# A change to a kernel

A Trainium2 kernel in Tile. Each change is traced through the code before it is run; then its result is given, and at the end why.

## The inputs

From the reference program:

~~~python
D_MODEL = 1024
BATCH = 1
SEQ = 256
DEPTH = 2
DEC_BATCH = 1
DEC_SEQ = 1024
PAST_LEN = 256
GRID_W = 64
N_EVEN = (DEPTH + 1) // 2
N_ODD = DEPTH // 2
A_WIDTH = D_MODEL // 2
A_HEADS = 4
A_HEAD_DIM = A_WIDTH // A_HEADS
A_HALF = A_HEAD_DIM // 2
B_WIDTH = D_MODEL - A_WIDTH
B_HEAD = 64
B_HEADS = B_WIDTH // B_HEAD
LORA_W = 64
LORA_A = 64
LORA_G = 128
IN_B = 3 * B_WIDTH + 2 * LORA_W + 2 * LORA_A + LORA_G
IN_EVEN = 3 * A_WIDTH + IN_B
C_GROUPS = 8
C_GROUP_DIM = D_MODEL // C_GROUPS
D_FF = 2816
ROPE_BASE = 10000.0
Q_BLOCK = 128
RMS_EPS = 1e-6
LNX_EPS = 64e-5
kernel_name = "hybrid_diffattn_rwkv7_fnet_prefix_step"
_drawn_inputs = setup_inputs
def setup_inputs(seed: int = 0) -> dict:
    key = jax.random.key(seed)
    ks = jax.random.split(key, 32)
    D = D_MODEL
    def nrm(k, shape, s):
        return jax.random.normal(k, shape, jnp.float32) * s
    return {
        "x_prompt": nrm(ks[0], (BATCH, SEQ, D), 1.0),
        "x_sample": nrm(ks[1], (DEC_BATCH, DEC_SEQ, D), 1.0),
        "cache_k": nrm(ks[2], (DEC_BATCH, N_EVEN, PAST_LEN, A_HEADS, A_HEAD_DIM), 1.0),
        "cache_v": nrm(ks[3], (DEC_BATCH, N_EVEN, PAST_LEN, A_HEADS, A_HEAD_DIM), 1.0),
        "state_wkv": nrm(ks[4], (DEC_BATCH, N_EVEN, 2, B_HEADS, B_HEAD, B_HEAD), 0.5),
        "c": nrm(ks[5], (DEC_BATCH, D), 1.0),
        "c_ctx": nrm(ks[6], (D,), 1.0),
        "w_ada": nrm(ks[7], (DEPTH, D, 6 * D), 0.5 * D ** -0.5),
        "b_ada": nrm(ks[8], (DEPTH, 6 * D), 0.02),
        "norm_gains": 1.0 + nrm(ks[9], (DEPTH, 4, D), 0.05),
        "w_in_even": nrm(ks[10], (N_EVEN, D, IN_EVEN), D ** -0.5),
        "w_out_even": nrm(ks[11], (N_EVEN, D, D), D ** -0.5),
        "diff_lambda": nrm(ks[12], (N_EVEN, 4, A_HALF), 0.1),
        "diff_subln": 1.0 + nrm(ks[13], (N_EVEN, A_HEAD_DIM), 0.05),
        "rwkv_shift_mu": jax.random.uniform(ks[14], (N_EVEN, 2, IN_B), jnp.float32, 0.0, 0.5),
        "rwkv_w0": jax.random.uniform(ks[15], (N_EVEN, 2, B_WIDTH), jnp.float32, -6.0, -1.0),
        "rwkv_w2": nrm(ks[16], (N_EVEN, 2, LORA_W, B_WIDTH), 0.1),
        "rwkv_a0": nrm(ks[17], (N_EVEN, 2, B_WIDTH), 0.1),
        "rwkv_a2": nrm(ks[18], (N_EVEN, 2, LORA_A, B_WIDTH), 0.1),
        "rwkv_g2": nrm(ks[19], (N_EVEN, LORA_G, B_WIDTH), LORA_G ** -0.5),
        "rwkv_kvec": jnp.array([0.85, 1.0, 0.0], jnp.float32)[None, :, None]
        + nrm(ks[20], (N_EVEN, 3, B_WIDTH), 0.1),
        "rwkv_lnx": jnp.array([1.0, 0.0], jnp.float32)[None, :, None]
        + nrm(ks[21], (N_EVEN, 2, B_WIDTH), 0.05),
        "w_out_odd": nrm(ks[22], (N_ODD, D, D), D ** -0.5),
        "w_ffn_in": nrm(ks[23], (DEPTH, D, 2 * D_FF), D ** -0.5),
        "ffn_conv": nrm(ks[24], (DEPTH, 3, D_FF), 3 ** -0.5),
        "ffn_conv_b": nrm(ks[25], (DEPTH, D_FF), 0.02),
        "w_ffn_out": nrm(ks[26], (DEPTH, D_FF, D), D_FF ** -0.5),
    }
def setup_inputs(seed=0):
    import zlib
    import numpy as np
    out = dict(_drawn_inputs(seed))
    spreads = {}
    factors = {'state_wkv': 172.436,
     'diff_lambda': 4.247,
     'diff_subln': 47.337,
     'ffn_conv_b': 7.766,
     'cache_k': 2.971,
     'rwkv_g2': 3.425,
     'rwkv_lnx': 4.596}
    for name, (base, spread) in spreads.items():
        noise = np.random.default_rng([zlib.crc32(name.encode()), seed]).standard_normal(out[name].shape)
        drawn = base * np.exp(spread * noise) if base else spread * noise
        out[name] = __import__('jax').numpy.asarray(drawn.astype(out[name].dtype))
    for name, factor in factors.items():
        out[name] = (out[name] * factor).astype(out[name].dtype)
    return out
~~~

## The kernel

This version passes the check below. Parts that the changes do not touch are left out, as marked.

~~~python
import math
from contextlib import ExitStack
import numpy as np
import concourse.bass as bass
import concourse.tile as tile
from concourse import mybir
from concourse._compat import with_exitstack
F32 = mybir.dt.float32
F32R = mybir.dt.float32r
AF = mybir.ActivationFunctionType
ALU = mybir.AluOpType
AX = mybir.AxisListType
PSUM = bass.MemoryType.PSUM
D = 1024
LS, LP = 1024, 256
T = LS + LP
# ... lines 17 to 24 left out
C = 64
QB = 6
NC_S, NC_P = LS // C, LP // C
# ... lines 28 to 30 left out
def host_tables():
# ... lines 32 to 51 left out
    inv = (f32(10000.0) ** (-np.arange(16, dtype=f32) / f32(16))).astype(f32)
    row = np.repeat(np.arange(rows, dtype=f32), 64)
    col = np.tile(np.arange(64, dtype=f32), rows)
    ang = np.concatenate([row[:, None] * inv, col[:, None] * inv], axis=-1).astype(f32)
# ... lines 56 to 58 left out
    t["rcos"] = cos[:, fr].T
    t["rsin"] = sin[:, fr].T * np.where(ch % 2 == 0, -1.0, 1.0)[:, None]
# ... lines 61 to 86 left out
def hybrid_step(ctx: ExitStack, tc: tile.TileContext, i: dict, o: dict):
    nc = tc.nc
    def pool(stack, name, bufs=1, space=None, side=None):
        kw = {"space": space} if space is not None else {}
        if side is not None:
# ... lines 92 to 94 left out
    x_d = [tc.dram_tile([T, D], F32, name=f"x_d{j}") for j in range(3)]
    wor_d = tc.dram_tile([8, 63, D], F32, name="wor_d")
    fb_d = tc.dram_tile([15, 128, T], F32, name="fb_d")
    q_d = tc.dram_tile([NH, 128, T], F32, name="q_d")
    k_d = tc.dram_tile([NH, 128, T], F32, name="k_d")
    v_d = tc.dram_tile([T, 512], F32, name="v_d")
    yab_d = tc.dram_tile([D, T], F32, name="yab_d")
# ... lines 102 to 110 left out
    def rsqrt(out, ss, scale, eps, pl, n, rows=128):
# ... lines 112 to 115 left out
        half = eps_c[:rows, 0:1].to_broadcast([rows, n]) if n > 1 else eps_c[:rows, 0:1]
# ... lines 117 to 146 left out
    def ada_steps(l, j, wp, pp, tag, nb, kn, wb, sb):
# ... lines 148 to 171 left out
        bc = lambda t: t.unsqueeze(1).to_broadcast([128, 2, 4])
# ... lines 173 to 177 left out
        if gi is not None:
# ... lines 179 to 198 left out
    def hparts(pl, n):
        return [[pl.tile([128, n], F32R, name=f"h{q}{k}_{n}") for q in "hl"] for k in range(KD)]
    def hpairs(sample, prompt):
        return [tuple(zip(*st)) for st in zip(sample, prompt)]
    def x_rows(src, t0, n):
        if src is None:
            return i["x_sample"][0, t0:t0 + n] if t0 < LS else i["x_prompt"][0, t0 - LS:t0 - LS + n]
        return src[t0:t0 + n]
    def norm_h(pl, tags, pp, tag, nb, src, chunks, hh, A, B):
        tx, tj, tt = tags
        nx = 0
        for t0, n in chunks:
# ... lines 211 to 224 left out
            for k in range(KD):
# ... lines 226 to 229 left out
                nc.scalar.activation(
                    hi, ps[:, :n], AF.Identity, bias=B[:, cnd, k:k + 1], scale=A[:, cnd, k:k + 1]
                )
                t = pl.tile([128, 512], F32, tag=tt[0], bufs=tt[1], name="nt")
                nc.vector.tensor_scalar(
                    out=t[:, :n], in0=ps[:, :n], scalar1=A[:, cnd, k:k + 1], scalar2=B[:, cnd, k:k + 1],
# ... lines 236 to 245 left out
    def norm_tile(pl, tt, pp, tag, nb, xs, t0, hh, A, B):
        cnd = 0 if t0 < LS else 1
        for k0 in range(0, KD, 4):
# ... lines 249 to 252 left out
            for e in range(4):
                k = k0 + e
                hi, lo = hcols(hh[k], 0, t0, 128), hcols(hh[k], 1, t0, 128)
                nc.scalar.activation(
                    hi, ps[:, e, :], AF.Identity, bias=B[:, cnd, k:k + 1], scale=A[:, cnd, k:k + 1]
                )
                nc.vector.tensor_scalar(
                    out=t[:, e, :], in0=ps[:, e, :], scalar1=A[:, cnd, k:k + 1], scalar2=B[:, cnd, k:k + 1],
# ... lines 261 to 282 left out
    with ExitStack() as st:
# ... lines 284 to 293 left out
        with ExitStack() as st2:
# ... lines 295 to 297 left out
            for _ in ada_blocks([(0, j) for j in (2, 3, 0, 1)], xp, pp, "t", 3, 2, 6, 2):
                pass
            A = mod_cols(0, 1)
            B = mod_cols(0, 0)
            norm_h(xp, ([("nx", 6)], ("njk", 1), ("nt", 2)), pp, "t", 3, None, CH, hh, A, B)
# ... lines 303 to 320 left out
        with ExitStack() as st2:
            wp = pool(st2, "wp")
            pp = pool(st2, "pp", space=PSUM)
            for cb in range(4):
# ... lines 325 to 334 left out
                if cb % 2 == 1:
                    for ti in range(T // 128):
# ... lines 337 to 352 left out
        with ExitStack() as st2:
# ... lines 354 to 362 left out
            def do_qk(h, dst, col):
                pss = proj_cm(pp, col + h * 128)
                x = wp.tile([128, T], F32, tag="qx", bufs=2, name="qx")
# ... lines 366 to 377 left out
                if dst is k_d:
# ... lines 379 to 386 left out
            def do_fb(ti):
                pss = proj_cm(pp, 1536 + ti * 128)
                fp = wp.tile([128, T + 4], F32, tag="fpad", bufs=2, name="fpad")
                nc.gpsimd.memset(fp[:, 0:1], 0.0)
                nc.gpsimd.memset(fp[:, LS + 1:LS + 3], 0.0)
                nc.gpsimd.memset(fp[:, T + 3:T + 4], 0.0)
# ... lines 393 to 395 left out
                f = wp.tile([128, T + 2], F32, tag="fsh", bufs=2, name="fsh")
                nc.vector.tensor_scalar(
                    out=f, in0=fp[:, 1:T + 3], scalar1=mc[:, ti:ti + 1], scalar2=None, op0=ALU.mult
                )
                nc.vector.scalar_tensor_tensor(
                    out=f, in0=fp[:, 0:T + 2], scalar=mu[:, 0, ti:ti + 1], in1=f, op0=ALU.mult, op1=ALU.add
                )
                nc.vector.scalar_tensor_tensor(
                    out=f, in0=fp[:, 2:T + 4], scalar=mu[:, 1, ti:ti + 1], in1=f, op0=ALU.mult, op1=ALU.add
# ... lines 405 to 410 left out
                nc.gpsimd.dma_start(out=fb_d[ti, :, LS:T], in_=f[:, LS + 2:T + 2])
# ... lines 412 to 428 left out
            def attn_tiles(h, ks, vt, nk, q0, nq):
                nch = [(n0, min(512, nk - n0)) for n0 in range(0, nk, 512)]
                nj = len(nch)
                for t0 in range(q0, q0 + nq, 128):
# ... lines 433 to 460 left out
                    b3 = lambda t: t.unsqueeze(2).to_broadcast([128, 2, nj])
# ... lines 462 to 482 left out
                    for kb in range(nk // 128):
                        nc.tensor.matmul(
                            pv, lhsT=wt[:, kb, :], rhs=vt[:, kb, :], start=(kb == 0), stop=(kb == nk // 128 - 1)
# ... lines 486 to 508 left out
            def attn_head(h):
                hs = slice(h * 128, (h + 1) * 128)
                ks = [at.tile([128, 1280], F32R, tag=f"ks{m}", name="ks") for m in range(2)]
                vt = at.tile([128, 10, 128], F32, tag="vt", name="av")
                key_stack(ks, h, 0, LS, 256)
                nc.sync.dma_start(
                    out=vt[:, 0:2, :], in_=i["cache_v"][0, 0, :, h, :].rearrange("(a p) d -> p a d", p=128)
                )
                nc.sync.dma_start(out=vt[:, 2:10, :], in_=v_d[0:LS, hs].rearrange("(a p) d -> p a d", p=128))
# ... lines 518 to 526 left out
                yield from attn_tiles(h, ks, vt, 1280, 0, LS)
                ks = [at.tile([128, 1280], F32R, tag=f"ks{m}", name="ksp") for m in range(2)]
                vt = at.tile([128, 10, 128], F32, tag="vt", name="avp")
                key_stack(ks, h, LS, LP, 0)
                nc.sync.dma_start(out=vt[:, 0:2, :], in_=v_d[LS:T, hs].rearrange("(a p) d -> p a d", p=128))
                yield from attn_tiles(h, ks, vt, 256, LS, LP)
# ... lines 533 to 539 left out
            for n, f in enumerate(todo):
                if n >= n0:
                    for _ in range((n + 1 - n0) * 40 // (len(todo) - n0) - (n - n0) * 40 // (len(todo) - n0)):
                        next(tiles)
                f()
            for _ in tiles:
                pass
    with ExitStack() as st:
        rc = pool(st, "rc")
        rw = pool(st, "rw")
        pp = pool(st, "pp2", space=PSUM)
        mk = [rc.tile([128, 128], F32, name=f"mk{d}") for d in range(2)]
        bones = rc.tile([128, 2], F32, name="bones")
        for t_, src in (
            (mk[0], i["mf"]), (mk[1], i["mb"]), (bones, i["bones"]),
        ):
            nc.gpsimd.dma_start(out=t_, in_=src)
        kv = rc.tile([128, 3, 4], F32, name="kv")
        wa0 = rc.tile([128, 2, 2, 4], F32, name="wa0")
        for j in range(3):
            nc.gpsimd.dma_start(out=kv[:, j, :], in_=i["rwkv_kvec"][0, j].rearrange("(k p) -> p k", p=128))
        for d in range(2):
            nc.gpsimd.dma_start(out=wa0[:, 0, d, :], in_=i["rwkv_w0"][0, d].rearrange("(k p) -> p k", p=128))
            nc.gpsimd.dma_start(out=wa0[:, 1, d, :], in_=i["rwkv_a0"][0, d].rearrange("(k p) -> p k", p=128))
        nc.vector.tensor_scalar(out=wa0, in0=wa0, scalar1=0.5, scalar2=None, op0=ALU.mult)
        kv1h = rc.tile([128, 2, 4], F32, name="kv1h")
        nc.vector.tensor_scalar(out=kv1h[:, 0, :], in0=kv[:, 1, :], scalar1=0.5, scalar2=None, op0=ALU.mult)
        nc.vector.tensor_scalar(
            out=kv1h[:, 1, :], in0=kv[:, 1, :], scalar1=-0.5, scalar2=1.0, op0=ALU.mult, op1=ALU.add
        )
        bonk = rc.tile([128, 4, 2], F32, name="bonk")
        for p in range(4):
            nc.vector.tensor_scalar(out=bonk[:, p, :], in0=bones, scalar1=kv[:, 2, p:p + 1], scalar2=None, op0=ALU.mult)
        cmask = rc.tile([128, 256], F32, name="cmask")
        nc.gpsimd.memset(cmask, 1.0)
        nc.gpsimd.memset(cmask.rearrange("p (c s) -> p c s", s=C)[:, :, 0:1], 0.0)
        sbd = [[rc.tile([128, 128], F32, name=f"sbd{d}{j}") for j in range(4)] for d in range(2)]
        for d in range(2):
            for j in range(4):
                nc.gpsimd.memset(sbd[d][j], 0.0)
        bds = [rc.tile([128, 4, 2, 128], F32, name=f"bd{j}") for j in range(2)]
        tzs = [[rc.tile([128, 4, 2, 64], F32, name=f"tz{d}{j}") for j in range(2)] for d in range(2)]
        for t_ in bds + tzs[0] + tzs[1]:
            nc.gpsimd.memset(t_, 0.0)
        nw = [0, 0, [0, 0]]
        ada = ada_blocks(
# ... lines 586 to 596 stand in the diff
        jobs.append([(p, LS) for p in range(4)])
        c3 = lambda t: t.rearrange("p (c s) -> p c s", s=C)
        fl = lambda t: t.rearrange("p a b -> p (a b)")
        def head_sums(src, wt, out, acc):
            ps = pp.tile([128, NTP, 2], F32, tag="g", bufs=2, name="hs_ps")
            for j in range(NTP):
                nc.tensor.matmul(ps[:, j, :], lhsT=src[:, j * 128:(j + 1) * 128], rhs=wt, start=True, stop=True)
            if acc is None:
                nc.vector.tensor_copy(out, ps)
            else:
                nc.vector.tensor_tensor(out=out, in0=ps, in1=acc, op=ALU.add)
        def flips(n, src):
            ps = pp.tile([128, 4, 128], F32, tag="g", bufs=2, name="fl_ps")
            for j in range(n):
                nc.tensor.transpose(ps[:, j, :], src(j), ident)
            return ps[:, 0:n, :]
        def lora(p, d, src, w, which, out):
            ps = pp.tile([128, NP], F32, tag="lo", bufs=LOB, name="lora_ps")
            nc.tensor.matmul(ps, lhsT=w[HS[d], which, :], rhs=src[HS[d], which, :], start=True, stop=True)
            nc.scalar.activation(out, ps, AF.Tanh, bias=wa0[:, which, d, p:p + 1], scale=0.5)
        def piece_prep(J, j):
            p, t0 = J["pcs"][j]
            j0 = NTP * j
            if J.get("wp") != p:
                J["wp"] = p
                J["w"] = rw.tile([128, 2, 128], F32, tag="w2", bufs=2, name="w2")
                for e, nm in enumerate(("rwkv_w2", "rwkv_a2")):
                    for d in range(2):
                        nc.sync.dma_start(out=J["w"][HS[d], e, :], in_=i[nm][0, d, :, p * 128:(p + 1) * 128])
            r = rw.tile([128, NP], F32, tag="r", bufs=4, name="r")
            k = rw.tile([128, NP], F32, tag="k", bufs=4, name="k")
            v = rw.tile([128, NP], F32, tag="tmp", bufs=2, name="v")
            nc.sync.dma_start(out=k, in_=fb_d[4 + p, :, t0:t0 + NP])
            nc.sync.dma_start(out=v, in_=fb_d[8 + p, :, t0:t0 + NP])
            nc.sync.dma_start(out=r, in_=fb_d[p, :, t0:t0 + NP])
            sq = rw.tile([128, NP], F32, tag="tmp", bufs=2, name="sq")
            nc.scalar.activation(sq, k, AF.Square, scale=kv[:, 0, p:p + 1])
            ss = rw.tile([128, NTP, 2], F32, tag="kk_ss", name="kk_ss")
            head_sums(sq, bones, ss, None)
            nc.scalar.copy(J["vt"][:, j0:j0 + NTP, :], flips(NTP, lambda e: v[:, e * 128:(e + 1) * 128]))
            rs = rw.tile([128, NTP, 2], F32, tag="kk_rs", name="kk_rs")
            rsqrt(fl(rs), fl(ss), 1.0, 1e-12, rw, 2 * NTP)
            rsx = rw.tile([128, NTP, 2, 64], F32, tag="tmp", bufs=2, name="rsx")
            nc.vector.tensor_scalar(
                out=rsx, in0=rs.unsqueeze(3).to_broadcast([128, NTP, 2, 64]), scalar1=0.5, scalar2=None, op0=ALU.mult
            )
            kkh = rw.tile([128, NP], F32, tag="kkh", bufs=4, name="kkh")
            nc.vector.scalar_tensor_tensor(
                out=kkh, in0=k, scalar=kv[:, 0, p:p + 1], in1=fl(flips(NTP, lambda e: fl(rsx[:, e]))),
# ... lines 646 to 648 left out
        def unit_values(J, d, j):
# ... lines 650 to 655 left out
            kr = U["kr"] = rw.tile([128, NCP, 2, C], F32, tag=f"kr{d}", bufs=QB, name="kr")
# ... lines 657 to 662 left out
            e1 = rw.tile([128, NCP, C + 1], F32, tag="e1", bufs=2, name="e1")
# ... lines 664 to 667 left out
            if d == 0:
                nc.gpsimd.memset(e1[:, :, 0:1], 1.0)
                nc.scalar.activation(e1[:, :, 1:C + 1], sc, AF.Exp, scale=-0.5 * KAPPA)
                nc.scalar.activation(c3(e2), sc, AF.Exp, scale=0.5 * KAPPA)
                ea, er, wc = e1[:, :, 0:C], e1[:, :, 1:C + 1], C
            else:
                nc.vector.tensor_scalar(
                    out=e1[:, :, 0:1], in0=sc[:, :, C - 1:C], scalar1=-1.0, scalar2=None, op0=ALU.mult
                )
                nc.vector.tensor_tensor(
                    out=e1[:, :, 1:C + 1], in0=sc, in1=sc[:, :, C - 1:C].to_broadcast([128, NCP, C]),
                    op=ALU.subtract,
                )
                nc.scalar.activation(c3(e2), e1[:, :, 0:C], AF.Exp, scale=-0.5 * KAPPA)
                nc.scalar.activation(e1, e1, AF.Exp, scale=0.5 * KAPPA)
                ea, er, wc = e1[:, :, 1:C + 1], e1[:, :, 0:C], 0
            nc.vector.tensor_copy(wcol, e1[:, :, wc:wc + 1])
            bk = rw.tile([128, NCP, 2, C], F32, tag="bkk", bufs=2, name="bk")
# ... lines 686 to 700 left out
            nc.gpsimd.tensor_tensor(
                out=bkw, in0=bk.rearrange("p c a s -> p c (a s)"), in1=wcol.to_broadcast([128, NCP, 128]), op=ALU.mult
# ... lines 703 to 709 left out
        def unit_products(J, d, j):
# ... lines 711 to 713 left out
            msk = mk[d].unsqueeze(1).to_broadcast([128, 4, 128])
            pss = [pp.tile([128, NCP, 128], F32, tag="g", bufs=2, name="G_ps") for _ in range(2)]
# ... lines 716 to 727 left out
            bon = J["bon"][:, NTP * j:NTP * (j + 1)]
            head_sums(ta, bonk[:, J["pcs"][j][0], :], bon, bon if j in J["seen"] else None)
# ... lines 730 to 733 left out
        def job_new(jn):
            J = dict(pcs=jobs[jn], P=jn == 4, u=[[None] * 4, [None] * 4], sh={}, seen=set())
            J["l"] = rw.tile([128, 32, 32], F32, tag="ix", name="il")
            J["vt"] = rw.tile([128, NT, 128], F32, tag="vt", bufs=2, name="vt")
            J["bon"] = rw.tile([128, NT, 2], F32, tag="bon", bufs=2, name="bon")
            if not J["P"]:
                J["si"] = rw.tile([64, 2, 2, 64], F32, tag="si", bufs=1, name="si")
                for d in range(2):
                    nc.sync.dma_start(
                        out=J["si"][:, d], in_=i["state_wkv"][0, 0, d, 2 * jn:2 * jn + 2].rearrange("h i j -> i h j")
                    )
            return J
        def job_prep(J):
            units = [(d, 3 - j if d and not J["P"] else j) for j in range(4) for d in range(2)]
            for n, (d, je) in enumerate(units):
                if n == 4:
                    unit_products(J, *units[3])
                    yield
                if je not in J["sh"]:
                    piece_prep(J, je)
                unit_values(J, d, je)
                yield
                if n not in (0, 4):
                    unit_products(J, *units[n - 1])
                    yield
            unit_products(J, *units[-1])
            yield
        def inverses(J):
            nn = rw.tile([128, 32, 32], F32, tag="nn", name="nn")
            nc.vector.transpose(nn[0:64].rearrange("p s t -> p t s"), J["l"][0:64])
            nc.vector.transpose(nn[64:128], J["l"][64:128])
            x = rw.tile([128, 32, 32], F32, tag="ix", name="x")
            xf = x.rearrange("p s t -> p (s t)")
            nc.gpsimd.memset(xf, 0.0)
            nc.gpsimd.memset(xf[:, 0:1024:33], 1.0)
            for kk in range(31):
                nt, ns = 31 - kk, kk + 1
                tm = rw.tile([128, 256], F32, tag="tm", name="tm")
                tmv = tm[:, 0:ns * nt].rearrange("p (s t) -> p s t", t=nt)
                nc.vector.tensor_tensor(
                    out=tmv, in0=nn[:, kk:kk + 1, kk + 1:32].to_broadcast([128, ns, nt]),
                    in1=x[:, 0:ns, kk:kk + 1].to_broadcast([128, ns, nt]), op=ALU.mult,
                )
                nc.vector.tensor_tensor(out=x[:, 0:ns, kk + 1:32], in0=x[:, 0:ns, kk + 1:32], in1=tmv, op=ALU.add)
                if kk % 4 == 3:
                    yield
            xn = rw.tile([128, 32, 32], F32, tag="nn", name="xn")
            xt = rw.tile([128, 32, 32], F32, tag="t2", name="xt")
            nc.vector.transpose(xt, x)
            nc.vector.transpose(xn, x.rearrange("p s t -> p t s"))
            nc.scalar.copy(xn[0:32], xt[64:96])
            yield
            savt = rw.tile([128, NT, 2, 128], F32, tag="sav", bufs=1, name="sav")
            nc.vector.tensor_copy(savt[64:128, :, 0, :], J["vt"][0:64])
            nc.scalar.copy(savt[64:128, :, 1, :], J["vt"][64:128])
            J["sav"] = savt.rearrange("p a b s -> p (a b) s")
            J["x"] = xn, xt
            yield
        def transforms(J):
            sav = J["sav"]
            xn, xt = J["x"]
            for j in range(4):
                for d in range(2):
                    je = 3 - j if d and not J["P"] else j
                    f0, s0 = 32 * d, 32 * (1 - d)
                    fr, sr = slice(f0, f0 + 32), slice(s0, s0 + 32)
                    src, tn = ((xt, xn), (xn, xn))[d]
                    g, gv = J["u"][d][je]["g"], J["u"][d][je]["gv"]
                    nw[2][d] = 1 - nw[2][d]
                    tz = tzs[d][nw[2][d]]
                    tv = tz.rearrange("p c h s -> p (c h) s")
                    n0, nn_ = 2 * NCP * je, 2 * NCP
                    for b in range(2):
                        bs, ls = slice(32 * b, 32 * b + 32), slice(64 * d + 32 * b, 64 * d + 32 * b + 32)
                        nc.scalar.copy(tv[bs, :, bs], src[ls, :, n0:n0 + nn_].rearrange("s t n -> s n t"))
                    ps = pp.tile([64, 2 * NCP, 32], F32, tag="g", bufs=2, name="mq_ps")
                    qs = rw.tile([64, 2 * NCP, 32], F32, tag="ob", bufs=2, name="mqs")
                    for n in range(nn_):
                        nc.tensor.matmul(ps[sr, n, :], lhsT=gv[fr, n, sr], rhs=tv[fr, n, fr], start=True, stop=True)
                    nc.scalar.copy(qs[sr], ps[sr])
                    ps = pp.tile([64, 2 * NCP, 32], F32, tag="g", bufs=2, name="ms_ps")
                    for n in range(nn_):
                        nc.tensor.matmul(ps[sr, n, :], lhsT=tn[sr, :, n0 + n], rhs=qs[sr, n, :], start=True, stop=True)
                    nc.scalar.copy(tv[sr, :, fr], ps[sr])
                    pv = pp.tile([64, NCP, 2, 64], F32, tag="g", bufs=2, name="gv_ps")
                    for c in range(NCP):
                        for h in range(2):
                            nc.tensor.matmul(
                                pv[:, c, h, :], lhsT=g[64:128, c, h, 0:64], rhs=sav[64:128, NCP * je + c, HS[h]],
                                start=True, stop=True,
                            )
                    for c in range(0, NCP, 2):
                        ps = pp.tile([64, 2, 2, 128], F32, tag="g", bufs=2, name="tb_ps")
                        for e in range(2):
                            for h in range(2):
                                nc.tensor.matmul(
                                    ps[:, e, h, :], lhsT=tz[:, c + e, h, :], rhs=g[:, c + e, h, 64:192],
                                    start=True, stop=True,
                                )
                        nc.scalar.copy(g[0:64, c:c + 2, :, 64:192], ps)
# ... lines 834 to 846 stand in the diff
                    [(4 * e + (j if d == 0 else 3 - j), e, j == 0, False)
                     for q in range(0, 4, 2) for j in range(4) for e in (q, q + 1)] for d in range(2)
                ]
            else:
                steps = [[(j if d == 0 else NCJ - 1 - j, 0, False, j == NCJ - 1) for j in range(NCJ)]
                         for d in range(2)]
            S, nxt = [{}, {}], [0, 0]
            unit = lambda d, c: (J["u"][d][c // NCP], c % NCP)
            def state(d):
                nxt[d] = (nxt[d] + 1) % 4
                return sbd[d][nxt[d]]
            if not J["P"]:
                for d in range(2):
                    ps = pp.tile([128, 64], F32, tag="g", bufs=2, name="si_ps")
                    nc.tensor.transpose(ps, J["si"][:, d].rearrange("i h j -> i (h j)"), ident[0:64, 0:64])
                    S[d][0] = state(d)
                    for h in HS:
# ... lines 864 to 869 stand in the diff
                    U, cl = unit(d, c)
                    if e % 2:
                        chs[d] = pp.tile([128, 192], F32, tag="g", bufs=2, name="ch")
                    else:
                        chs[d] = pp.tile([128, 192], F32, tag=f"ch{d}", name="ch")
                    if not zero:
                        nc.tensor.matmul(chs[d][0:64, 0:128], lhsT=U["kr"][:, cl, 0, :], rhs=S[d][e], start=True, stop=True)
                for d in range(2):
                    c, e, zero, last = steps[d][j]
                    U, cl = unit(d, c)
                    gu = U["g"][0:64, cl, :, 0:64]
                    su = sav[0:64, c, :].rearrange("p (h s) -> p h s", s=64)
                    if zero:
                        nc.vector.tensor_scalar(out=su, in0=gu, scalar1=-1.0, scalar2=None, op0=ALU.mult)
                    else:
                        nc.vector.scalar_tensor_tensor(
                            out=su, in0=chs[d][0:64, 0:128].rearrange("p (h s) -> p h s", s=64), scalar=-1.0, in1=gu,
                            op0=ALU.mult, op1=ALU.subtract,
                        )
                for d in range(2):
                    c, e, zero, last = steps[d][j]
                    U, cl = unit(d, c)
                    if last:
                        continue
                    for h in range(2):
                        nc.tensor.matmul(
                            chs[d][HS[h], 128:192], lhsT=U["g"][:, cl, h, 128:192], rhs=sav[:, c, HS[h]],
                            start=True, stop=True,
                        )
                for d in range(2):
                    c, e, zero, last = steps[d][j]
                    U, cl = unit(d, c)
                    old[d] = S[d].get(e)
                    if last:
                        continue
                    S[d][e] = state(d)
                    for h in HS:
                        if zero:
                            nc.vector.tensor_copy(S[d][e][h, h], chs[d][h, 128:192])
                        else:
                            nc.vector.scalar_tensor_tensor(
                                out=S[d][e][h, h], in0=old[d][h, h], scalar=U["wcol"][h, cl], in1=chs[d][h, 128:192],
                                op0=ALU.mult, op1=ALU.add,
                            )
                for d in range(2):
                    c, e, zero, last = steps[d][j]
# ... lines 916 to 919 left out
                    if not zero:
                        nc.tensor.matmul(y, lhsT=U["kr"][:, cl, 1, :], rhs=old[d], start=True, stop=False)
# ... lines 922 to 926 left out
                    if j % 8 == 7:
                        c0 = 4 * (c // 8)
                        yo = J["y"][:, c0:c0 + 4, :]
                        if (j < 8 or J["P"]) and not (J["P"] and d):
# ... lines 931 to 933 left out
                    if J["P"] and j % 8 >= 6:
# ... lines 935 to 943 left out
        def job_post(J):
            y = J["y"]
            yv = y.rearrange("p a (h s) -> p (a h) s", s=64)
            mean = rw.tile([128, 2 * NT], F32, tag="ln_m", name="ln_m")
            var = rw.tile([128, 2 * NT], F32, tag="ln_v", name="ln_v")
            rs = rw.tile([128, 2 * NT], F32, tag="ln_r", name="ln_r")
            bc = lambda t: t.unsqueeze(2).to_broadcast([128, 2 * NT, 64])
            nc.vector.reduce_sum(mean, yv, axis=AX.X)
            nc.vector.tensor_scalar(out=mean, in0=mean, scalar1=1.0 / 64, scalar2=None, op0=ALU.mult)
            nc.vector.tensor_tensor(out=yv, in0=yv, in1=bc(mean), op=ALU.subtract)
            for a in range(0, 2 * NT, NT):
                sq = pp.tile([128, NT, 64], F32, tag="g", bufs=2, name="sq_ps")
                nc.scalar.activation(sq, yv[:, a:a + NT], AF.Square)
                nc.vector.reduce_sum(var[:, a:a + NT], sq, axis=AX.X)
            rsqrt(rs, var, 1.0 / 64, LNX_EPS, rw, 2 * NT)
            nc.vector.tensor_tensor(out=yv, in0=yv, in1=bc(rs), op=ALU.mult)
            pl = None
            for j, (p, t0) in enumerate(J["pcs"]):
                if p != pl:
                    pl = p
                    lnx = rw.tile([128, 2, 128], F32, tag="lnx", name="lnx")
                    g2 = rw.tile([128, 128], F32, tag="g2", name="g2")
                    nc.sync.dma_start(out=g2, in_=i["rwkv_g2"][0, :, p * 128:(p + 1) * 128])
                    for a in range(2):
                        nc.sync.dma_start(
                            out=lnx[:, a, :], in_=i["rwkv_lnx"][0, a, p * 128:(p + 1) * 128].partition_broadcast(128)
                        )
                j0 = NTP * j
                lv = lambda a: lnx[:, a, :].unsqueeze(1).to_broadcast([128, NTP, 128])
                ys, ts = y[:, j0:j0 + NTP, :], J["vb"][:, j0:j0 + NTP, :]
                nc.vector.tensor_tensor(out=ys, in0=ys, in1=lv(0), op=ALU.mult)
                nc.gpsimd.tensor_tensor(out=ts, in0=ts, in1=lv(1), op=ALU.add)
                nc.vector.tensor_tensor(out=ys, in0=ys, in1=ts, op=ALU.add)
                sg = rw.tile([128, NP], F32, tag="sg", bufs=1, name="sg")
                nc.sync.dma_start(out=sg, in_=fb_d[14, :, t0:t0 + NP])
                gp = pp.tile([128, NP], F32, tag="g", bufs=2, name="gg_ps")
                nc.tensor.matmul(gp, lhsT=g2, rhs=sg, start=True, stop=True)
                ob = rw.tile([128, NP], F32, tag="ob", bufs=2, name="ob")
                nc.scalar.copy(ob, gp)
                nc.vector.tensor_tensor(out=ob, in0=fl(flips(NTP, lambda e: y[:, j0 + e, :])), in1=ob, op=ALU.mult)
                nc.sync.dma_start(out=yab_d[512 + p * 128:512 + (p + 1) * 128, t0:t0 + NP], in_=ob)
                yield
        def run(*gens):
            todo = [[g, n, 0] for g, n in gens if n]
            while todo:
                t = min(todo, key=lambda t: (t[2] + 1) / t[1])
                t[2] += 1
                if next(t[0], 0) == 0 or t[2] == t[1]:
                    todo.remove(t)
        def steps(order, **gens):
            for c in order.replace(" ", ""):
# ... lines 995 to 1023 stand in the diff
        nc.gpsimd.dma_start(out=dst_rows(t0, 128), in_=f)
    st_a.close()
    st_w, st_h = ExitStack(), ExitStack()
    fw = pool(st_w, "fw1", side="right")
    hp = pool(st_h, "fh")
    hh = hpairs(hparts(hp, LS), hparts(hp, LP))
    mlp_in = hh, mod_cols(0, 4), mod_cols(0, 3)
    with ExitStack() as st:
        xp = pool(st, "ox")
        wp = pool(st, "ow", side="right")
        pp = pool(st, "op", space=PSUM)
        whl = []
        for k in range(KD):
            raw = xp.tile([128, D], F32, tag="of", bufs=2, name="o_raw")
            nc.sync.dma_start(out=raw, in_=i["w_out_even"][0, k * 128:(k + 1) * 128, :])
            hi = wp.tile([128, D], F32R, name=f"o_hi{k}")
            lo = wp.tile([128, D], F32R, name=f"o_lo{k}")
            split(raw, hi, lo)
            whl.append((hi, lo))
        gg = load_gates(xp, 0, 2)
        todo = []
        for t0 in range(0, T, 128):
            yh = fw.tile([128, KD, 128], F32R, tag="f_hi", bufs=2, name="oyh")
            yl = fw.tile([128, KD, 128], F32R, tag="f_lo", bufs=2, name="oyl")
            for k in range(0, KD, 4):
                y = fw.tile([128, 4, 128], F32, tag="f_raw", bufs=3, name="oy")
                nc.sync.dma_start(out=y, in_=yab_d.rearrange("(k p) t -> p k t", p=128)[:, k:k + 4, t0:t0 + 128])
                split(y, yh[:, k:k + 4], yl[:, k:k + 4])
            f = xp.tile([128, D], F32, tag="of", bufs=2, name="of")
            for hf in range(2):
                cs = slice(hf * 512, hf * 512 + 512)
                ps = pp.tile([128, 512], F32, tag="o", bufs=4, name="o_ps")
                for k in range(KD):
                    mm3(ps, (yh[:, k, :], yl[:, k, :]), (whl[k][0][:, cs], whl[k][1][:, cs]), k == 0, k == KD - 1)
                nc.scalar.copy(f[:, cs], ps)
            if todo:
                norm_tile(xp, ("nt", 2), pp, "n", 4, *todo.pop(), *mlp_in)
            finish_tile(xp, f, gg, None, lambda a, n: x_d[0][a:a + n], t0)
            if t0 < LS:
                xs = xp.tile([128, D], F32, tag="nxs", bufs=2, name="nxs")
                norm_scale(xp, ("njk", 1), f, xs)
                todo.append((xs, t0))
    def ffn(l, src, dst_rows, st, fw, hh, A, B, first, late, order, then):
        with st:
# ... lines 1068 to 1092 left out
            def mid(f, ws, chunks, steps=None):
                gp = wp.tile([128, T + 4], F32, tag="gp", name="gp")
                nc.gpsimd.memset(gp[:, 0:1], 0.0)
                nc.gpsimd.memset(gp[:, LS + 1:LS + 3], 0.0)
                nc.gpsimd.memset(gp[:, T + 3:T + 4], 0.0)
                ups = []
                for j, (t0, n) in enumerate(chunks):
                    if steps and j == 2:
                        wu = wload(f * 128)
                        for c in chunks[:2]:
                            ups.append(up(wu, *c))
                            next(steps)
                    o0 = t0 + 1 if t0 < LS else t0 + 3
                    nc.scalar.copy(gp[:, o0:o0 + n], up(ws, t0, n))
                    if steps and j < 2:
                        next(steps)
                cv = wp.tile([128, T + 2], F32, tag="cv", name="cv")
                nc.vector.tensor_scalar(
                    out=cv, in0=gp[:, 1:T + 3], scalar1=cw[:, 1, f:f + 1], scalar2=None, op0=ALU.mult
                )
                for j in (0, 2):
                    nc.vector.scalar_tensor_tensor(
                        out=cv, in0=gp[:, j:T + 2 + j], scalar=cw[:, j, f:f + 1], in1=cv, op0=ALU.mult, op1=ALU.add
                    )
                nc.scalar.activation(cv, cv, AF.Silu, bias=cw[:, 3, f:f + 1])
                if not steps:
                    wu = wload(f * 128)
                mh = wp.tile([128, T], F32R, tag="mh", bufs=3, name="mh")
                ml = wp.tile([128, T], F32R, tag="ml", bufs=3, name="ml")
                for j, (t0, n) in enumerate(chunks):
                    o0 = t0 if t0 < LS else t0 + 2
                    md = wp.tile([128, 512], F32, tag="md", bufs=2, name="md")[:, :n]
                    ps = ups[j] if j < len(ups) else up(wu, t0, n, "b" if steps else "a")
# ... lines 1126 to 1147 left out
            def down(f, mids, first):
                for hf in range(2):
                    ws = [down_w(f + e, hf, ("d_hi", "d_lo"), 3) for e in range(2)]
                    for j in range(T // 128):
# ... lines 1152 to 1169 left out
            def norms():
# ... lines 1171 to 1177 left out
                for x, t0 in last:
                    norm_tile(wp, ("md", 2), pp, "b", 4, x, t0, hh, A, B)
# ... lines 1180 to 1182 left out
            acc = [hp.tile([128, D], F32, name=f"acc{j}") for j in range(T // 128)]
# ... lines 1184 to 1205 left out
    F = {}
    def modulated(pl, cnd, nm):
        t = pl.tile([128, KD, 128], F32, name=f"{nm}{cnd}")
        nc.gpsimd.tensor_tensor(
            out=t, in0=F[nm].unsqueeze(1).to_broadcast([128, KD, 128]),
            in1=F["A"][:, cnd, :].unsqueeze(2).to_broadcast([128, KD, 128]), op=ALU.mult,
        )
        return t
    def fourier_tables():
# ... lines 1215 to 1218 left out
        F["A"] = mod_cols(1, 1)
# ... lines 1220 to 1253 left out
    with ExitStack() as st:
# ... lines 1255 to 1258 left out
        A, B = F["A"], F["B"]
# ... lines 1260 to 1267 left out
        def fold(cnd, n):
# ... lines 1269 to 1281 left out
            jn = n if cnd == 0 else 4
            for gq in (0, 4):
# ... lines 1284 to 1303 left out
                for w in range(2):
                    v = [
                        t[:, gq // 2:gq // 2 + 2, :].rearrange("p a (e c) -> p (a e) c", e=2) for t in F["ab"][jn][w]
# ... lines 1307 to 1311 left out
                a64 = [t[:, gq:gq + 4] for t in F["a64"][jn]]
# ... lines 1313 to 1332 left out
        nc.vector.tensor_tensor(out=z0[:, :, 0:2], in0=ps, in1=A.rearrange("p c k -> p k c"), op=ALU.mult)
# ... lines 1334 to 1452 left out
        for cnd in range(2):
            for n, _ in enumerate(sums(cnd)):
# ... lines 1455 to 1466 left out
        A, B = mod_cols(1, 4), mod_cols(1, 3)
# ... lines 1468 to 1482 left out
        E = {
# ... lines 1484 to 1488 left out
        def rms(xp, f, rows=128):
            ss = xp.tile([128, 1], F32, tag="nss", bufs=4, name="nss")
            nc.scalar.activation(E["j"]()[:rows], f, AF.Square, accum_out=ss[:rows])
# ... lines 1492 to 1500 left out
        def outputs(cnd, lt, g, xp, flip):
# ... lines 1502 to 1518 left out
            def norm(m):
                if cnd == 0:
                    norm_tile(xp, ("nt", 2), *E["n"], xs[m], t0s[m], hh, A, B)
# ... lines 1522 to 1535 left out
            for ps, cs in zip(E["f"](), (slice(0, 512), slice(512, 1024))):
# ... lines 1537 to 1548 left out
        def output0(xp):
# ... lines 1550 to 1568 left out
            nc.vector.tensor_tensor(out=z1, in0=ps[:, :, 0], in1=A[:, 0, :], op=ALU.mult)
# ... lines 1570 to 1591 left out
    def last_ones(wp, pp, norms):
        E["j"] = lambda: wp.tile([128, T + 2], F32, tag="cv", name="jk")[:, 0:D]
        E["f"] = lambda: [pp.tile([128, 512], F32, tag="b", bufs=4, name="f_ps") for _ in range(2)]
        E["n"] = pp, "b", 4
# ... lines 1596 to 1610 left out
    ffn(
        1, x2, y_rows, st_w, pool(st_w, "fw1", side="right"), hh, A, B,
        [(0, 384), (640, 384), (384, 256), (1024, 256)], last_ones, range(T // 128), lambda: None,
# ... lines 1614 to 1625 left out
def kernel(**inputs):
# ... lines 1627 to 1643 left out
    return tuple(r.results[0][f"out_{name}"] for name, _ in _OUTS)
~~~

## The check

Each version is built for the chip and then run in the instruction-level simulator with its race detector on. The run must end, and the outputs must be finite and agree with the reference within bounds. A version can fail by a data race, a semaphore race, a deadlock, NaN or inf, wrong values, a read of memory that it has not written, or a refusal by the build. The simulator fills memory that was never written with NaN and refuses most reads of bytes that still belong to an earlier tile. Tile gives a tile its slot at its first write; tiles of one tag take their slots in the order in which the code first writes them, while other ready work may be reordered; a deadlock over slots is found when the kernel is built.

## Change 1, to the kernel above

~~~diff
--- before.py
+++ after.py
@@ -586,11 +586,10 @@
             [(0, j) for j in range(4, 12)] + [(1, j) for j in range(12)], rw, pp, "ada", 1, 1, 2, 1
         )
         LOB = 1
-        A0, A1, A2 = 0, 20, 6
-        XP = "TTTT CTCTCTCT CCCCCCCCCCCC"
-        XS = "TTCTCTCC P CTPCTP CC P CTPCTP CC PP"
-        Y1 = "CEA CEAA CEA CEAA EAA EAA EAA EAA EAA"
-        Y2 = "POPOPOPOPPPPP AAAAA"
+        A0, A1 = 0, 20
+        XP = "TTOTTO COTCTCTOCT CCCCCCCCCCCC"
+        XS = "TTOP CTCTPO CCPPO CTPCTPO CCPP CTPCTP CCPP PPPPPP"
+        YS = "CEA CEAA CEA CEAA EAA EAA EAA EAA EAA"
         NT, NCJ = 8, 16
         NP, NTP, NCP = 256, 2, 4
         jobs = [[(p, NP * j) for j in range(4)] for p in range(4)]
@@ -834,13 +833,6 @@
                     nc.scalar.copy(g[0:64, :, :, 0:64], pv)
                     yield
         def chains(J):
-            J["y"] = rw.tile([128, NT, 128], F32, tag="y", name="y")
-            J["vb"] = rw.tile([128, NT, 128], F32, tag="vb", bufs=1, name="vb")
-            nc.gpsimd.tensor_tensor(
-                out=J["vb"].rearrange("p a (h s) -> p (a h) s", s=64),
-                in0=J["vt"].rearrange("p a (h s) -> p (a h) s", s=64),
-                in1=fl(J["bon"]).unsqueeze(2).to_broadcast([128, 2 * NT, 64]), op=ALU.mult,
-            )
             sav = J["sav"]
             if J["P"]:
                 steps = [
@@ -864,6 +856,15 @@
                         nc.scalar.copy(S[d][0][h, h], ps[h])
             yps = [None, None]
             for j in range(NCJ):
+                if j == 7:
+                    J["y"] = rw.tile([128, NT, 128], F32, tag="y", name="y")
+                if j == 8:
+                    J["vb"] = rw.tile([128, NT, 128], F32, tag="vb", bufs=1, name="vb")
+                    nc.gpsimd.tensor_tensor(
+                        out=J["vb"].rearrange("p a (h s) -> p (a h) s", s=64),
+                        in0=J["vt"].rearrange("p a (h s) -> p (a h) s", s=64),
+                        in1=fl(J["bon"]).unsqueeze(2).to_broadcast([128, 2 * NT, 64]), op=ALU.mult,
+                    )
                 chs, old = [None, None], [None, None]
                 for d in range(2):
                     c, e, zero, last = steps[d][j]
@@ -995,29 +996,20 @@
                 next(gens[c], 0)
         J = job_new(0)
         run((job_prep(J), 16), (ada, A0))
-        inv = inverses(J)
-        nxt = job_new(1)
-        prep = job_prep(nxt)
-        run((inv, 9), (ada, A1), (prep, 4))
-        run((prep, 4), (ada, A2))
+        run((inverses(J), 9), (ada, A1))
+        post = iter(())
         for jn in range(5):
-            chain, post = chains(J), job_post(J)
-            tr = transforms(J)
-            if nxt is None:
-                steps(XP, T=tr, C=chain, A=ada)
-                run((chain, 99))
-                run((post, 99))
-                for _ in ada:
-                    pass
-                break
-            steps(XS, T=tr, C=chain, P=prep, A=ada)
-            inv = inverses(nxt)
-            old = [chain, post]
-            steps(Y1, C=chain, E=inv, A=ada)
+            chain, tr = chains(J), transforms(J)
+            nxt = job_new(jn + 1) if jn < 4 else None
+            prep = job_prep(nxt) if nxt else iter(())
+            steps(XS if nxt else XP, T=tr, C=chain, P=prep, A=ada, O=post)
+            post = job_post(J)
+            if nxt:
+                steps(YS, C=chain, E=inverses(nxt), A=ada)
             J = nxt
-            nxt = job_new(jn + 2) if jn < 3 else None
-            prep = job_prep(nxt) if nxt else iter(())
-            steps(Y2, O=post, E=inv, A=ada, P=prep)
+        for _ in ada:
+            pass
+        run((post, 99))
     def finish_tile(xp, f, gg, src, dst_rows, t0):
         x = post_norm(xp, f, gg[0 if t0 < LS else 1], x_rows(src, t0, 128), None)
         nc.vector.tensor_tensor(out=f, in0=f, in1=x, op=ALU.add)
~~~

### Trace

1. Hunks, in order.
 - Constants: A2 goes. XP and XS gain O letters, and Y1/Y2 become YS. No buffer changes here, only the order of generator steps.
 - `chains` head: the creation of `J["y"]` (tag y, one slot) and `J["vb"]` (tag vb, bufs=1) and the GpSimd product into vb are removed.
 - `chains` loop: y is created at j == 7, and vb is created and filled at j == 8 from `J["vt"]` and `J["bon"]` (tags vt and bon, bufs=2).
 - Driver: the early `job_new(1)` and the eight early prep steps go. `job_post` of one job now runs inside the next job's XS or XP. ada is drained after the loop, then the last post runs.

2. Letter counts against yields.
 - `transforms` yields 4*2 = 8. XS has T 2+2+2+2 = 8, and XP has 4+4 = 8.
 - `job_prep`: n=0 gives 1 yield; n=1,2,3 give 2 each (7); n=4 gives `unit_products(J, *units[3])` and its values (9); n=5,6,7 give 2 each (15); the last product makes 16. XS has P 1+1+2+2+2+2+2+6 = 18, and `next(gens[c], 0)` absorbs the surplus.
 - `inverses` yields at kk = 3,7,...,27 (7), plus 2, giving 9. YS has E 4+5 = 9.
 - `job_post` yields once per piece, so 4. XS has O 4, and XP has O at TTO, TTO, CO, TO, also 4.
 - C: XS has 2+2+2+2+2+2 = 12 and YS has 4, giving 16 = NCJ. XP has 4+12 = 16.
 Nothing is left half emitted, provided the chain yields once per j. The yield is in lines left out, but every sample job of the passing order also gave exactly 12+4 C letters.

3. The removed `run((chain, 99))` for the prompt job. Could statements after the 16th yield be lost? The loop is `for j in range(NCJ)` and the prompt list has 2*4*2 = 16 entries, so 16 C letters reach j = 15. Lines 935 to 943 hold the tail and cannot be seen. The sample jobs share that generator and were never resumed a 17th time. The condition `if J["P"] and j % 8 >= 6:` indexes j, which places the prompt-only work inside the loop. No printed line needs a 17th resume.

4. y. Is `J["y"]` read before j == 7? The printed use is `yo = J["y"][:, c0:c0 + 4, :]` under `if j % 8 == 7`, first at j = 7.
 - Sample job: d=0 has c = 7 and c0 = 0; d=1 has c = 8 and c0 = 4. The condition `j < 8` takes the plain branch for both halves, so all of y is covered.
 - Prompt job: at j = 7, d=0 has e=1, c=7, c0=0; at j = 15, c=15, c0=4.
 - The prompt branch at j = 6 matches the last step of e = q, the end of a sequence whose state is final. Its lines are left out, so whether it names y is not printed. The pairing `% 8 >= 6` fits the two final states, not y.

5. y's single slot. post(jn-1) edits and reads y(jn-1), then y(jn) wants the slot. In XS the fourth O follows six C (j = 0..5), and y(jn) is first written in the 8th C (j = 7). In XP the fourth O follows three C. All accessors of the old y precede the new first write in code order, so the slot frees. No cycle.

6. vb. vb(jn) is written at j = 8, the 9th C, also after the fourth O. It is read by post(jn), which starts in the next iteration after YS has issued C13..C16. `ts = J["vb"][...]` therefore finds a whole tile: the product covers all `2 * NT` head rows. It reads SBUF only, on GpSimd, in fp32, so there is no PSUM operand. The later `nc.gpsimd.tensor_tensor(out=ts, ...)` is ordered by Tile's tracked dependency on vb.

7. vt and bon now live longer, until the 9th C of their own job. vt(jn+1) is first written at P1, with vt(jn) live: two slots, two tiles. vt(jn+2) comes at P1 of the next iteration, when vt(jn)'s last reader (vb at j = 8) is already issued. bon(jn+1) is the same: its first write is the `head_sums` in `unit_products`, after P1. Is bon(jn) modified after vb reads it? Its own prep ended before its inverses. Closed.

8. Unit tiles, `kr{d}` with QB = 6. Four units of job jn per direction are live while job jn+1 adds its own. Its third d=0 unit is n = 4, at P9, which follows nine C; the first unit of jn needs only j = 0..3. The third d=1 unit (n = 5, P10) follows ten C. The fourth units at P12 and P14 follow twelve C and need eight. For d=1 the first prepared piece is 3 and the chain begins at c = 15, unit 3, so the orders agree. The slot counts of g and wcol are left out; the new order prepares units later than the old one, which had two per direction before the first T, so live counts do not rise.

9. Tag ix (one slot). l(jn+1) is written by products from P3, and the preceding tile x(jn) is last read in the transposes of inverses(jn), issued earlier. x(jn+1) follows the nn transposes that read l. Tags nn and t2: nn(jn+1) is written at the first E in YS, and xn(jn), xt(jn) are last read by T, with all eight T issued in XS. Tag sav (bufs=1): savt(jn+1) is written at E9, and the last reader of sav(jn) is C16, beside E4. All close.

10. si (bufs=1) is the one out-of-order tag. `job_new(jn + 1)` issues the DMA into si(jn+1) before C1 of chain(jn) transposes si(jn). Could this be a deadlock? The DMA waits for that transpose. The transpose needs only si(jn), ident and a g PSUM tile behind those of T, O and P. None of those reads si(jn+1), whose only reader is chain(jn+1). Other ready work may pass the waiting DMA, so no cycle closes. For jn = 3 the new job is the prompt one and has no si.

11. Transforms ahead of chains. C1 needs units j=0 of both directions: two T precede. j = 4 needs T4, issued before C3. j = 8 (C9) needs T6, placed before C7. j = 12 needs T8, placed before C11. Prompt: C1 and C2 use units 0 and 1, and four T precede. j = 8 needs units 2 and 3, and eight T are issued by C5.

12. PSUM tag g (bufs=2), with post now amid chains. In a post piece `gp` is copied to ob before `flips` reads, and `sq_ps` is consumed in its loop. No g tile is held across a yield in post; `chs` is local to its step. Tag ob (bufs=2) is shared by mqs and post's ob, each used up inside its own step. lnx and g2 persist across post's yields, but only one post is active and no other tile has those tags.

13. Names and lifetimes. `post = job_post(J)` binds J before `J = nxt`, so the last post keeps the prompt job. `iter(())` serves the empty O. The gens passed cover every letter of XS, XP and YS. ada gets 20 + 4*16 steps, then the drain, before any later `mod_cols`. Rows 512 to 1023 of yab_d are fully written by four posts in XS/XP and the final run, before the projection section.

14. Weighing. No slot cycle, no unwritten read and no lost step was found. The riskiest new access is the deferred y and vb against the overlapped post of the previous job. The string `CTPCTPO` closes it: the fourth O comes after six C, before j = 7. What remains is the unseen tail of `chains` (lines 935 to 943) for the prompt job. The forecast is a pass.

Verdict before the run: it passes the check (chance of passing: 92 in 100).

### Result

The version passed the check.

## Why change 1 passed

A near version produced NaN or inf:

~~~text
NonfiniteError: yab_d_67 has 16384 nan elements, 25%
~~~

From that version to this one:

~~~diff
--- before.py
+++ after.py
@@ -588,6 +588,6 @@
         LOB = 1
         A0, A1 = 0, 20
-        XP = "TTOTTO CTCTCTCTO CCCCCCCCCCCC"
-        XS = "TTP CTCTPO CCPP O CTPCTP CCP O CTPCTP CCPP O PPPPPP"
+        XP = "TTOTTO COTCTCTOCT CCCCCCCCCCCC"
+        XS = "TTOP CTCTPO CCPPO CTPCTPO CCPP CTPCTP CCPP PPPPPP"
         YS = "CEA CEAA CEA CEAA EAA EAA EAA EAA EAA"
         NT, NCJ = 8, 16
~~~

The easiest break is a lost step. `post` is now a suspended generator, advanced only by `O` letters inside `steps(XS if nxt else XP, ..., O=post)`. The next statement, `post = job_post(J)`, drops whatever is left. `job_post` yields once per piece, four times, and each step ends in a store into `yab_d`. Both strings must therefore hold four `O`: XS has four, and `"TTOTTO COTCTCTOCT CCCCCCCCCCCC"` has four. The last post gets `run((post, 99))`.

The near version's XP, `"TTOTTO CTCTCTCTO CCCCCCCCCCCC"`, has three. Post of job 3 loses its last piece, p = 3, t0 = 768, so rows 896 to 1023, columns 768 to 1023 of `yab_d` stay unwritten. The output projection reads `[128, 4, 128]`, 65536 elements. One of its four k blocks is 128 × 128 = 16384, the message's count and 25%. That the reported read is this one is likely, since the message names no columns. The rule comes from the code; the NaN fill comes from the check.

The near XS also has four `O`, two of them after the eighth C, where the new y is first written. That version still built and ran to the NaN.

On a chip. No chip run of this version is shown, and a pass in the simulator leaves that open.

The trace in hindsight. The forecast was right. Step 2 decided it by counting four `O` in XP against four yields; step 13 confirmed that rows 512 to 1023 of `yab_d` are fully written. One clause of step 8 is miscounted: the old order had two units per direction before the first T only for the first job. From the second job on, Y2 gave nine P before it, so three units for d=0. The conclusion, that the new order prepares units later, stands. Step 14 ranked the y and vb slots as the riskiest place, but the near version, with two `O` after the eighth C, reported no slot fault; its fault was the missing fourth `O` in XP. Steps 3 and 4 rested on left-out lines of `chains`; the pass shows that the prompt job needs no 17th resume and that y is not touched before j = 7 in a way that matters. Step 8 rested on left-out slot counts, and step 10 on Tile letting other work pass the waiting `si` load; the pass settles both for the build and simulator.

To carry over. When a suspended generator is advanced by a hand-written schedule string and then rebound without a drain, count its letters in every string, the last iteration's included, against its yields and the stores each step makes.
